# A change to a kernel

A Trainium2 kernel in Tile. Each change is traced through the code before it is run; then its result is given, and at the end why.

## The inputs

From the reference program:

~~~python
D_MODEL = 1024
BATCH = 1
SEQ = 512
DEPTH = 2
DEC_BATCH = 8
DEC_SEQ = 1
PAST_LEN = 1024
PAGE_SIZE = 128
N_A_LAYERS = DEPTH // 2
N_B_LAYERS = DEPTH - N_A_LAYERS
D_PLE = 256
EPS = 1e-6
D_RNN = (5 * D_MODEL) // 4
N_RG_BLOCKS = 16
RG_BLOCK = D_RNN // N_RG_BLOCKS
RG_CONV_W = 4
RG_C = 8.0
D_FF = 3 * D_MODEL
FFN_CONV_W = 3
HEAD_DIM = 64
N_HEADS = D_MODEL // HEAD_DIM
N_KV_HEADS = 2
HPG = N_HEADS // N_KV_HEADS
L_CMP = 32
D_CMP = 16
CMP_HIDDEN = 2 * HEAD_DIM
L_SLC = 64
N_SEL = 16
WINDOW = 512
Q_BLOCK = 128
ROPE_THETA = 10000.0
NEG = -1e30
kernel_name = 'hawk_nsa_yoco_decoder_step'
~~~

## The kernel

This version passes the check below. Parts that the changes do not touch are left out, as marked.

~~~python
from contextlib import ExitStack
import numpy as np
import concourse.bass as bass
import concourse.tile as tile
from concourse import mybir
from concourse._compat import with_exitstack
F32 = mybir.dt.float32
F32R = mybir.dt.float32r
BF = mybir.dt.bfloat16
I32 = mybir.dt.int32
AF = mybir.ActivationFunctionType
OP = mybir.AluOpType
# ... lines 13 to 15 left out
NP = 512
NS = 8
NT = NP + NS
HN = NT // 2
TC = 524
# ... lines 21 to 24 left out
T_BUFS = 59
W_BUFS = 8
RAW_BUFS = 3
CID, CRM, CG, CMD, CMC = 0, 128, 256, 384, 512
# ... lines 29 to 59 left out
def kernel_body(ctx: ExitStack, tc: tile.TileContext, I, O):
    nc = tc.nc
    act, dve, pool, pe, sp = nc.scalar, nc.vector, nc.gpsimd, nc.tensor, nc.sync
    P = ctx.enter_context(tc.tile_pool(name="sb", bufs=1))
    PP = ctx.enter_context(tc.tile_pool(name="ps", bufs=1, space=PSUM))
    def T(dt=F32):
        return P.tile([128, TC], dt, name="t", tag="t", bufs=T_BUFS)
    def W(dt=F32R):
        return P.tile([128, 1024], dt, name="w", tag="w", bufs=W_BUFS)
    def RAW():
        return P.tile([128, 2048], F32, name="raw", tag="raw", bufs=RAW_BUFS)
    def MM():
        return PP.tile([128, 2, 512], F32, name="mm", tag="mm", bufs=3)
    def TR():
        return PP.tile([128, 512], F32, name="tr", tag="tr", bufs=2)
    def f32(ap):
        return ap.bitcast(F32)
    def k3(ap, a):
        return ap.rearrange("p (a b) -> p a b", a=a)
    def halves(ap):
        return ap.rearrange("p (h n) -> p h n", h=2)
    def split(src, hi, lo, hi_eng=None, lo_eng=None):
        if hi_eng is None or hi_eng is act:
            act.activation(hi, src, AF.Copy)
        else:
            hi_eng.tensor_copy(hi, src)
        (lo_eng or dve).tensor_sub(lo, src, f32(hi))
    def mm3(out, wh, wl, xh, xl, start, stop):
        pe.matmul(out, wh, xh, start=start, stop=False)
        pe.matmul(out, wl, xh, start=False, stop=False)
        pe.matmul(out, wh, xl, start=False, stop=stop)
    cst = P.tile([128, CCOS], F32, name="cst")
    x = P.tile([128, 8, NT], F32, name="x")
    vec = P.tile([128, 530], F32, name="vec")
    ones = P.tile([128, 2], F32R, name="ones")
    onesf = P.tile([128, 2], F32, name="onesf")
    ident = cst[:, CID:CID + 128]
    def x_in(src, dst, blocks, nt):
        for s, rows, col in blocks:
            raw = RAW()
            sp.dma_start(raw[:rows, :nt * 128], s)
            for q in range(0, nt, 4):
                n = min(4, nt - q)
                ps = TR()
                for a in range(n):
                    pe.transpose(ps[:, a * rows:(a + 1) * rows],
                                 raw[:rows, (q + a) * 128:(q + a + 1) * 128], ident[:rows, :rows])
                eng = act.copy if (q // 4) % 2 else dve.tensor_copy
                eng(dst(q, n, col, rows), k3(ps[:, :n * rows], n))
    sp.dma_start(cst[:, :], I["consts"][:, 0:CCOS])
    xp = I["x_prompt"][0]
    x_in(None, lambda q, n, col, rows: x[:, q:q + n, col:col + rows],
         [(xp[tb * 128:(tb + 1) * 128, :], 128, tb * 128) for tb in range(4)] +
         [(I["x_sample"].rearrange("b t d -> (b t) d"), NS, NP)], 8)
# ... lines 114 to 116 left out
    def vadd(name, ap):
        voff[name] = sum(a.shape[0] for a in vrows)
        vrows.append(ap)
# ... lines 120 to 128 left out
    vadd("cmp_b1", I["cmp_b1"])
# ... lines 130 to 133 left out
    vraw = [T() for _ in range(2)]
    r0 = 0
    for ap in vrows:
        a = 0
        while a < ap.shape[0]:
# ... lines 139 to 141 left out
            sp.dma_start(vraw[b // 4][q:q + n, (b % 4) * 128:(b % 4 + 1) * 128], ap[a:a + n, :])
            a += n
        r0 += ap.shape[0]
    ps = TR()
    for b in range(4):
        pe.transpose(ps[:, b * 128:(b + 1) * 128], vraw[0][:, b * 128:(b + 1) * 128], ident)
    dve.tensor_copy(vec[:, 0:512], ps)
    ps = TR()
    pe.transpose(ps[:, 0:18], vraw[1][:18, 0:128], ident[:18, :18])
    dve.tensor_copy(vec[:, 512:530], ps[:, 0:18])
    def V(name, i=0):
        c = voff[name] + i
        return vec[:, c:c + 1]
    sml = P.tile([128, 64], F32, name="sml")
    rgs = P.tile([128, 2, 10], F32, name="rgs")
    def rg_scales():
        lam = vec[:, voff["rg_lambda"]:voff["rg_lambda"] + 10]
        z, a, b, c = (sml[:, 10 * q:10 * q + 10] for q in range(4))
        dve.tensor_scalar(a, lam, -1.0, None, op0=OP.mult)
        dve.tensor_tensor(b, a, lam, op=OP.min)
        act.activation(z, b, AF.Exp)
        dve.tensor_scalar(b, z, 2.0, None, op0=OP.add)
        dve.reciprocal(c, b)
        dve.tensor_mul(z, z, c)
        dve.tensor_mul(b, z, z)
        dve.tensor_scalar(c, b, 1.0 / 17, 1.0 / 15, op0=OP.mult, op1=OP.add)
        for q in (13, 11, 9, 7, 5, 3, 1):
            dve.tensor_mul(c, c, b)
            dve.tensor_scalar(c, c, 1.0 / q, None, op0=OP.add)
        dve.tensor_mul(c, c, z)
        dve.tensor_scalar(a, a, 0.0, None, op0=OP.max)
        dve.scalar_tensor_tensor(a, c, 2.0, a, op0=OP.mult, op1=OP.add)
        dve.tensor_scalar(rgs[:, 0, :], a, 4.0, None, op0=OP.mult)
        dve.tensor_scalar(rgs[:, 1, :], a, -8.0, None, op0=OP.mult)
    class Stream:
        def __init__(self):
# ... lines 178 to 184 stand in the diff
            for q, v in enumerate(views):
                self.units.append((c, v, q == len(views) - 1))
        def ahead(self, limit=None):
            top = len(self.units) if self.stop is None else self.stop
            if limit is not None:
                top = min(top, limit)
            while self.nsplit < top and len(self.live) < W_BUFS // 2:
                c, v, last = self.units[self.nsplit]
                self.load_to(c)
                raw = self.raws[c]
                src, k, m = v(raw)
                hi, lo = W(), W()
                h = hi[:, :k * m].rearrange("p (k m) -> p k m", k=k)
                l = lo[:, :k * m].rearrange("p (k m) -> p k m", k=k)
                split(src, h, l)
                self.live[self.nsplit] = (h, l)
                if last:
                    del self.raws[c]
                self.nsplit += 1
# ... lines 204 to 210 stand in the diff
                self.nload += 1
        def take(self):
            u = self.used
            self.used += 1
            if u >= self.nsplit:
                self.ahead(u + 1)
            return u, self.live[u]
        def done(self, u):
            del self.live[u]
    ws = Stream()
    def add_cols(w, K, c0, n):
        wv = w.rearrange("(k p) n -> p k n", p=128)
        def load(raw):
            sp.dma_start(k3(raw[:, :K * 256], K), wv[:, :, c0 + n * 128:c0 + n * 128 + 256])
        ws.add(load, K * 256, [
            (lambda raw, q=q: (k3(raw[:, :K * 256], K)[:, :, q * 128:(q + 1) * 128], K, 128)) for q in range(2)])
    def add_dense(w, K, c0, N):
        for n in range(0, N, 2):
            add_cols(w, K, c0, n)
    def add_pin(w):
        wv = w.rearrange("(k p) n -> p k n", p=128)
        def load(raw):
            sp.dma_start(k3(raw[:, :2048], 2), wv)
        ws.add(load, 2048, [
            (lambda raw, q=q: (k3(raw[:, :2048], 2)[:, :, q * 512:(q + 1) * 512], 2, 512)) for q in range(2)])
    def add_out10(w):
        wv = w.rearrange("(k p) n -> p k n", p=128)
        for n in range(8):
            def load(raw, n=n):
                sp.dma_start(k3(raw[:, :1280], 10), wv[:, :, n * 128:(n + 1) * 128])
            ws.add(load, 1280, [(lambda raw, q=q: (k3(raw[:, :1280], 10)[:, 5 * q:5 * q + 5, :], 5, 128))
                                for q in range(2)])
    def gate_tiles(m):
        lo, hi = m * 128, m * 128 + 128
        b0, b1 = lo // 80, (hi - 1) // 80
        return sorted({k for b in range(b0, b1 + 1) for k in range(b * 80 // 128, (b * 80 + 79) // 128 + 1)})
    def add_gates(m):
# ... lines 248 to 250 left out
        def load(raw):
            pool.memset(raw[:, :2 * nk * 128], 0.0)
            rv = k3(raw[:, :2 * nk * 128], 2 * nk)
            for gi, w in enumerate((I["rg_w_a"], I["rg_w_x"])):
                for ki, k in enumerate(ks):
                    for b in range(lo // 80, (hi - 1) // 80 + 1):
                        c0, c1 = max(lo, b * 80), min(hi, b * 80 + 80)
                        p0, p1 = max(k * 128, b * 80), min(k * 128 + 128, b * 80 + 80)
                        if p0 < p1:
                            sp.dma_start(rv[p0 - k * 128:p1 - k * 128, gi * nk + ki, c0 - lo:c1 - lo],
                                         w[0, b, p0 - b * 80:p1 - b * 80, c0 - b * 80:c1 - b * 80])
        ws.add(load, 2 * nk * 128, [lambda raw: (k3(raw[:, :2 * nk * 128], 2 * nk), 2 * nk, 128)])
    def add_ffn(i):
        wu = I["ffn_w_up"][i].rearrange("(k p) (s n) -> p k s n", p=128, s=2)
        wd = I["ffn_w_down"][i]
        def up(j):
            def load(raw):
                for s in range(2):
                    sp.dma_start(raw.rearrange("p (k s n) -> p k s n", k=8, s=2)[:, :, s, :],
                                 wu[:, :, s, j * 128:(j + 1) * 128])
            ws.add(load, 2048, [
                (lambda raw, s=s: (raw.rearrange("p (k s n) -> p k s n", k=8, s=2)[:, :, s, :], 8, 128))
# ... lines 273 to 280 left out
    def ffn_order():
        o = []
        for c in range(3):
            for jj in range(8):
                o.append(("up", 8 * c + jj))
                if c and jj == 0:
                    o.append(("down", c - 1))
        o.append(("down", 2))
        return o
    def emit_k(ps, h, l, ki, xh, xl, first, last, m=128):
        seq = ((h, xh), (l, xh), (h, xl))
        for q, (w, xx) in enumerate(seq):
            for hf in range(2):
                pe.matmul(ps[:m, hf, 0:HN], w[:, ki, :m], xx[:, hf * HN:(hf + 1) * HN],
                          start=first and q == 0, stop=last and q == 2)
    def dense(N, K, rhs, post, kouter=1, parts=1, m=128):
        n = 0
        while n < N:
            g = min(kouter if n == 0 else 1, N - n)
            us = [[ws.take() for _ in range(parts)] for _ in range(g)]
            pss = [MM() for _ in range(g)]
            kk = K // parts
            for k in range(K):
                for a in range(g):
                    h, l = us[a][k // kk][1]
                    emit_k(pss[a], h, l, k % kk, rhs[k][0], rhs[k][1], k == 0, k == K - 1, m)
            for a in range(g):
                for u, _ in us[a]:
                    ws.done(u)
                post(n + a, pss[a])
            ws.ahead()
            n += g
    class Norm:
        def __init__(self):
            self.acc = None
        def add(self, xj):
            sq = T()
            act.activation(sq[:, :NT], xj, AF.Square)
            if self.acc is None:
# ... lines 320 to 322 left out
        def rstd(self):
            hi, lo = T(F32R), T(F32R)
            acc = self.acc[:, :NT]
            split(acc, hi[:, :NT], lo[:, :NT])
            ps = TR()
            for c in range(5):
                c0 = c * 128 if c < 4 else NT - 128
                pe.matmul(ps[:, 2 * c:2 * c + 2], hi[:, c0:c0 + 128], ones, start=True, stop=False)
                pe.matmul(ps[:, 2 * c:2 * c + 2], lo[:, c0:c0 + 128], ones, start=False, stop=True)
            s = P.tile([128, 4, 5], F32, name="nrm", tag="nrm", bufs=2)
            yi = P.tile([128, 5], I32, name="nri", tag="nri", bufs=2)
            v, v2, y, t = (s[:, q, :] for q in range(4))
            dve.tensor_scalar(v, k3(ps[:, 0:10], 5)[:, :, 0], 1.0 / D, EPS, op0=OP.mult, op1=OP.add)
            dve.tensor_scalar(yi, v.bitcast(I32), -0.5, 1597463007.0, op0=OP.mult, op1=OP.add)
            dve.tensor_scalar(v2, v, -0.5, None, op0=OP.mult)
            yc = yi.bitcast(F32)
            for _ in range(4):
                dve.tensor_mul(t, yc, yc)
                dve.tensor_mul(t, t, v2)
                dve.scalar_tensor_tensor(y, t, 1.5, yc, op0=OP.add, op1=OP.mult)
                yc = y
            return y
        def bcast(self, y):
            r = T()
            ps = TR()
            for c in range(4):
                pe.transpose(ps[:, c * 128:(c + 1) * 128], y[:, c:c + 1].to_broadcast([128, 128]), ident)
            act.copy(r[:, 0:NP], ps)
            ps = TR()
            pe.transpose(ps[:, 0:128], y[:, 4:5].to_broadcast([128, 128]), ident)
            act.copy(r[:, NP:NT], ps[:, 120:128])
            return r
        def full(self):
            return self.bcast(self.rstd())
    def make_xg(xj, g):
        h, l = T(F32R), T(F32R)
        act.activation(h[:, :NT], xj, AF.Copy, scale=g)
        dve.scalar_tensor_tensor(l[:, :NT], xj, g, f32(h[:, :NT]), op0=OP.mult, op1=OP.subtract)
        return h, l
    def evac_scaled(dst, ps, r):
        dve.tensor_mul(halves(dst), ps[:, :, 0:HN], halves(r[:, :NT]))
    rgo = [("g", 0), ("g", 1), ("g", 2)]
    for m in range(10):
        rgo.append(("y", m))
        if m + 3 < 10:
            rgo.append(("g", m + 3))
    add_dense(I["rg_w_in"][0], 8, DR, 10)
    wy = I["rg_w_in"][0].rearrange("(k p) n -> p k n", p=128)
    for kind, m in rgo:
        if kind == "g":
            add_gates(m)
        else:
            def load(raw, m=m):
                sp.dma_start(k3(raw[:, :1024], 8), wy[:, :, m * 128:(m + 1) * 128])
            ws.add(load, 1024, [lambda raw: (k3(raw[:, :1024], 8), 8, 128)])
    add_out10(I["rg_w_out"][0])
# ... lines 379 to 385 stand in the diff
    add_dense(I["attn_w_qg"][0], 8, 0, 8)
    stop_qg = len(ws.units)
    add_dense(I["attn_w_o"][0], 8, 0, 8)
    add_ffn(1)
    add_dense(I["ple_w_gate"][1], 8, 0, 8)
    ws.load_to(RAW_BUFS - 3)
    nm = Norm()
    xg = []
    for j in range(8):
        nm.add(x[:, j, :])
        xg.append(make_xg(x[:, j, :], V("g_mix", j)))
    ws.ahead()
    rstd = nm.full()
    rg_scales()
    rg_t, rg_p, rg_o = T(), T(), T()
    hst = rg_t[:, 0:240].rearrange("p (m b k) -> p m b k", m=10, b=8)
    h0 = k3(rg_t[:, 240:320], 10)
    pre = k3(rg_p[:, 0:80], 10)
    tm2 = k3(rg_p[:, 80:160], 10)
    hr = T()
    sc = I["state_rg_conv"][0].rearrange("b k (c f) -> c (b k) f", c=5)
    for c in range(5):
        sp.dma_start(hr[c * 24:(c + 1) * 24, 0:256], sc[c])
    for m in range(10):
        sp.dma_start(hr[m * 8:(m + 1) * 8, 256:384], I["state_rg_h"][0][:, m * 128:(m + 1) * 128])
    ps = TR()
    for t in range(2):
        pe.transpose(ps[:, t * 120:(t + 1) * 120], hr[:120, t * 128:(t + 1) * 128], ident[:120, :120])
    pe.transpose(ps[:, 240:320], hr[:80, 256:384], ident[:80, :80])
# ... lines 415 to 419 left out
    for k in range(3):
        dst = pre if k == 0 else tm2
        pool.tensor_mul(dst, hst[:, :, :, k], cw[:, k, :].unsqueeze(2).to_broadcast([128, 10, 8]))
        if k:
            pool.tensor_add(pre, pre, tm2)
    sp.dma_start(O["rg_conv_sample"][0][:, 0:2, :], I["state_rg_conv"][0][:, 1:3, :])
    pti = P.tile([128, 8], I32, name="pti")
    ptf = P.tile([128, 8], F32, name="ptf")
    idx = P.tile([128, 8], I32, name="idx")
    ptab = I["page_table"]
    for q in range(8):
        sp.dma_start(pti[16 * q:16 * q + 16, :], bass.AP(tensor=ptab.tensor, offset=ptab.offset + q,
                                                        ap=[[0, 16], [8, 8], [1, 1]]))
    dve.tensor_copy(ptf, pti)
    dve.tensor_scalar(idx, ptf, 16.0, cst[:, CPM:CPM + 1], op0=OP.mult, op1=OP.add)
    def gather(cache, b):
        t = RAW()
        pool.indirect_dma_start(
            out=t, out_offset=None, in_=cache.rearrange("n (q r) j g d -> (n q) (r j g d)", r=8),
            in_offset=bass.IndirectOffsetOnAxis(ap=idx[:, b:b + 1], axis=0))
        return t.rearrange("p (r j c) -> p r j c", r=8, j=2)
# ... lines 441 to 443 left out
    def post_xr(m, ps):
        xr, xc = T(), T()
        pool.memset(xr[:, 0:3], 0.0)
        evac_scaled(xr[:, 3:3 + NT], ps, rstd)
        pool.tensor_copy(st_c[:, :, m], xr[:, NP:NP + 11])
        act.activation(xc[:, :NT], xr[:, 3:3 + NT], AF.Identity, scale=V("rg_cw", 30 + m), bias=V("rg_conv_b", m))
        for d in (1, 2, 3):
            dve.scalar_tensor_tensor(xc[:, :NP], xr[:, 3 - d:3 - d + NP], V("rg_cw", (3 - d) * 10 + m),
                                     xc[:, :NP], op0=OP.mult, op1=OP.add)
        pool.tensor_add(xc[:, NP:NT], xc[:, NP:NT], pre[:, m, :])
        h, l = T(F32R), T(F32R)
        split(xc[:, :NT], h[:, :NT], l[:, :NT])
        xcs[m] = (h, l)
    dense(10, 8, xg, post_xr, kouter=2)
    rr, xi, zz, aa, yh = {}, {}, {}, {}, [None] * 10
    def gates(m):
        ks = gate_tiles(m)
        nk = len(ks)
        u, (h, l) = ws.take()
        pr, pi = MM(), MM()
        for gi, ps in enumerate((pr, pi)):
            for ki, k in enumerate(ks):
                emit_k(ps, h, l, gi * nk + ki, xcs[k][0], xcs[k][1], ki == 0, ki == nk - 1)
        ws.done(u)
        r, i = T(), T()
        act.activation(halves(r[:, :NT]), pr[:, :, 0:HN], AF.Sigmoid, bias=V("rg_b_a", m))
        act.activation(halves(i[:, :NT]), pi[:, :, 0:HN], AF.Sigmoid, bias=V("rg_b_x", m))
# ... lines 471 to 474 left out
        ws.ahead()
# ... lines 476 to 523 left out
        ps = TR()
# ... lines 525 to 532 left out
    def ple_in(i):
        ph, pl = [T(F32R) for _ in range(2)], [T(F32R) for _ in range(2)]
        pf = [T() for _ in range(2)]
        pp = I["p_prompt"][i, 0]
# ... lines 537 to 548 left out
    def pin_units(pt):
        res = []
# ... lines 551 to 574 left out
    def ffn_state(i):
        raw = T()
# ... lines 577 to 582 left out
        for q, (r, n) in enumerate(((raw, 4), (raw2, 2))):
            ps = TR()
            for t in range(n):
                pe.transpose(ps[:, t * 128:(t + 1) * 128], r[:, t * 128:(t + 1) * 128], ident)
            act.copy(hist[q][:, :n * 128], ps[:, :n * 128])
# ... lines 588 to 590 left out
        for t in range(6):
            q, tt = (0, t) if t < 4 else (1, t - 4)
            hv = hist[q][:, tt * 128:(tt + 1) * 128].rearrange("p (c b k) -> p c b k", c=8, k=2)
            for k in range(2):
                dst = (tv if k else pv).rearrange("p (c t) b -> p c t b", t=6)[:, :, t, :]
                pool.tensor_mul(dst, hv[:, :, :, k], wv[:, k, :, t].unsqueeze(2).to_broadcast([128, 8, 8]))
        pool.tensor_add(pv, pv, tv)
        sp.dma_start(O["ffn_conv_sample"][i][:, 0, :], I["state_ffn_conv"][i][:, 1, :])
        return pv
    def ffn(i, xg, rstd, pv, nm, xgn):
        st = k3(T()[:, 0:480], 10)
        tiles = {}
        hh = {}
        def half(j, ps):
            up, t = T(), T()
            pool.memset(up[:, 0:2], 0.0)
            evac_scaled(up[:, 2:2 + NT], ps, rstd)
            pool.tensor_copy(st[:, :, j], up[:, NP:NP + 10])
            act.activation(t[:, :NT], up[:, 2:2 + NT], AF.Identity, scale=V(f"fw{i}", 96 + j), bias=V(f"fb{i}", j))
            for d in (1, 2):
                dve.scalar_tensor_tensor(t[:, :NP], up[:, 2 - d:2 - d + NP], V(f"fw{i}", (2 - d) * 48 + j),
                                         t[:, :NP], op0=OP.mult, op1=OP.add)
            pool.tensor_add(t[:, NP:NT], t[:, NP:NT], pv[:, j, :])
            return t
        def post(q, ps, j):
            tiles[q] = half(j + 24 * q, ps)
            if q:
                a, b = tiles[0][:, :NT], tiles[1][:, :NT]
                act.activation(a, a, AF.Gelu_apprx_tanh)
                dve.tensor_mul(a, a, b)
                h, l = T(F32R), T(F32R)
                split(a, h[:, :NT], l[:, :NT])
                hh[j] = (h, l)
        first = True
        for kind, v in ffn_order():
            if kind == "up":
                dense(2, 8, xg, lambda q, ps, v=v: post(q, ps, v), kouter=2 if first else 1)
                first = False
            else:
                last = v == 2
                rhs = [hh.pop(8 * v + k) for k in range(8)]
                if last:
                    xg.clear()
                    pins.append(pin_units(ple_in(i)))
                dense(8, 8, rhs, into_x("g_ple", 8 * i, nm if last else None, xgn), kouter=2 if last else 1)
        return st
    def ffn_state_out(i, st):
        for q0, n in ((0, 4), (4, 1)):
            ps = TR()
            for q in range(n):
                pe.transpose(ps[:96, q * 128:(q + 1) * 128],
                             st.rearrange("p r t -> p (r t)")[:, (q0 + q) * 96:(q0 + q + 1) * 96], ident)
            t = T()
            act.copy(t[:96, :n * 128], ps[:96, :n * 128])
            for q in range(n):
                for e in range(2):
                    r = 2 * (q0 + q) + e
                    dst = O["ffn_conv_prompt"][i, 0, r] if r < 2 else O["ffn_conv_sample"][i, r - 2, 1]
                    sp.dma_start(dst.rearrange("(m p) -> m p", p=128),
                                 t[e * 48:(e + 1) * 48, q * 128:(q + 1) * 128])
    def ple(i, xg, rstd, pin, after):
        def post(n, ps):
            z = T()
            evac_scaled(z[:, :NT], ps, rstd)
            act.activation(z[:, :NT], z[:, :NT], AF.Sigmoid)
            pool.tensor_mul(z[:, :NT], z[:, :NT], pin[n][:, :NT])
            dve.tensor_add(x[:, n, :], x[:, n, :], z[:, :NT])
            after(n)
        dense(8, 8, xg, post, kouter=2)
    nm, xgn = Norm(), []
    dense(8, 10, yh, into_x("g_ffn", 0, nm, xgn), parts=2, kouter=2)
    yh = None
    pv = ffn_state(0)
    rstd = nm.full()
    nm, xgp = Norm(), []
    st = ffn(0, xgn, rstd, pv, nm, xgp)
    rstd = nm.full()
    ffn_state_out(0, st)
    nmk, xgk = Norm(), []
    def after0(n):
        xgk.append(make_xg(x[:, n, :], V("g_kv", n)))
        nmk.add(x[:, n, :])
    ple(0, xgp, rstd, pins.pop(), after0)
    xgp = None
    cosT, sinT = T(), T()
# ... lines 676 to 712 stand in the diff
    pool.memset(w2a[:, 0:448], 0.0)
    for c in (0, 192, 256, 320):
        pool.tensor_copy(w2a[:, c:c + 64], w2r[:, 0:64])
    pool.tensor_copy(w2a[:, 384:448], w2r[:, 64:128])
    w2h, w2l = T(F32R), T(F32R)
    split(w2a[:, :448], w2h[:, :448], w2l[:, :448])
    posr = T()
    sp.dma_start(posr[:32, 0:128], I["cmp_pos"].rearrange("l j d -> l (j d)"))
    ps = TR()
    pe.transpose(ps[:, 0:32], posr[:32, 0:128], ident[:32, :32])
    posf = P.tile([128, 2, 16], F32, name="posf")
    poshl = P.tile([128, 2, 16, 2], F32R, name="poshl")
    for j in range(2):
        for l2 in range(2):
            dve.tensor_copy(posf[l2 * 64:(l2 + 1) * 64, j, :],
# ... lines 728 to 763 stand in the diff
        split(k3(src, 2), dst[:, tb % 2, :, 0, :], dst[:, tb % 2, :, 1, :])
    for tb in range(4):
        pa, pb = TR(), TR()
        c0 = tb * 128
        for q in range(4):
            pe.transpose(pa[:, q * 128:(q + 1) * 128], kv[q][:, c0:c0 + 128], ident)
        for q in range(2):
            pe.transpose(pb[:, q * 128:(q + 1) * 128], kv[4 + q][:, c0:c0 + 128], ident)
        ta, tb2 = T(), T()
        act.copy(ta[:, 0:512], pa)
        dve.tensor_copy(tb2[:, 0:256], pb[:, 0:256])
# ... lines 775 to 780 stand in the diff
    for q in range(4):
        pe.transpose(pa[:NS, q * 128:(q + 1) * 128], kv[q][:, NP:NT], ident)
    for q in range(2):
        pe.transpose(pb[:NS, q * 128:(q + 1) * 128], kv[4 + q][:, NP:NT], ident)
    kva, kvb = T(), T()
    act.copy(kva[:NS, 0:512], pa[:NS, :])
    dve.tensor_copy(kvb[:NS, 0:256], pb[:NS, 0:256])
    for q, name in enumerate(("cmp_kv_sample", "slc_kv_sample")):
        sp.dma_start(O[name].rearrange("b t j g d -> (b t) (j g d)"), kva[:NS, q * 256:(q + 1) * 256])
    wso = O["win_kv_sample"].rearrange("b t j g d -> b t (j g d)")
    sp.dma_start(wso[:, 511, :], kvb[:NS, 0:256])
    cwk = I["cache_win_kv"].rearrange("b t j g d -> b t (j g d)")
    for b in range(NS):
# ... lines 794 to 897 stand in the diff
    dve.tensor_scalar(rstd8[:, :NT], rstd[:, :NT], 0.125, None, op0=OP.mult)
    gz = T()
    def post_g(n, ps):
        dve.tensor_mul(halves(gz[:48, :NT]), ps[:48, :, 0:HN], halves(rstd[:48, :NT]))
        act.activation(gz[:48, :NT], gz[:48, :NT], AF.Sigmoid)
    dense(1, 8, xgm, post_g, m=48)
    gq = P.tile([128, 4, 16, 3], F32, name="gq")
    gs = P.tile([NS, 48], F32, name="gs")
    g128 = P.tile([128, 3], F32, name="g128")
    gcv = P.tile([128, 4, 16], F32, name="gcv")
    def gate_t():
        ps = TR()
        for tb in range(4):
            pe.transpose(ps[:, tb * 48:(tb + 1) * 48], gz[:48, tb * 128:(tb + 1) * 128], ident[:48, :48])
        pe.transpose(ps[:NS, 192:240], gz[:48, NP:NT], ident[:48, :48])
        act.copy(gq.rearrange("p t h c -> p t (h c)"), k3(ps[:, 0:192], 4))
        act.copy(gs, ps[:NS, 192:240])
        for b in range(NS):
            sp.dma_start(g128[16 * b:16 * b + 16, :], gs[b:b + 1, :].rearrange("p (h c) -> p h c", c=3))
        dve.tensor_mul(gcv, gq[:, :, :, 0], cst[:, CVAL:CVAL + 4].unsqueeze(2).to_broadcast([128, 4, 16]))
    cb = T(BF)
    idb, mdb, mcb = (cb[:, q * 128:(q + 1) * 128] for q in range(3))
    dve.tensor_copy(idb, ident)
    dve.tensor_copy(mdb, cst[:, CMD:CMD + 128])
    dve.tensor_copy(mcb, cst[:, CMC:CMC + 128])
    def qstack(src, e):
        t = T(F32R)
        a, o = slice(e * 64, (e + 1) * 64), slice((1 - e) * 64, (2 - e) * 64)
        act.activation(t[a, :NP], src[a, :NP], AF.Copy)
        pool.tensor_sub(t[o, :NP], src[a, :NP], f32(t[a, :NP]))
        return t
    pcT = {}
    def cmp_quad(qd):
        qs = [qst.pop(4 * qd + hh) for hh in range(4)]
        g = qd // 2
        ps = MM()
        sv = ps[:, 0, :].rearrange("p (i h c) -> p i h c", i=4, h=4)
        pe.matmul(sv, idb, k3(mcb, 4).unsqueeze(2).to_broadcast([128, 4, 4, 32]), start=True, stop=False)
        for i in range(4):
            for hh in range(4):
                l = qs[hh][:, i * 128:(i + 1) * 128]
                pe.matmul(sv[:, i, hh, :], l, kch[:, g, :], start=False, stop=False)
                pe.matmul(sv[:, i, hh, :], l, kcl[:, g, :], start=False, stop=(i == 3 and hh == 3))
        pr = T()
        p16 = k3(pr[:, 0:512], 16)
        s16 = P.tile([128, 3, 16], F32, name="s16", tag="s16", bufs=2)
        dve.tensor_reduce(s16[:, 0, :], k3(ps[:, 0, :], 16), AX.X, OP.max, negate=True)
        dve.tensor_tensor(p16, k3(ps[:, 0, :], 16), s16[:, 0, :].unsqueeze(2).to_broadcast([128, 16, 32]), op=OP.add)
        act.activation(pr[:, 0:512], pr[:, 0:512], AF.Exp)
        dve.tensor_reduce(s16[:, 1, :], p16, AX.X, OP.add)
# ... lines 948 to 951 left out
    def cmp_t(qd, pr):
        pt = TR()
        for i in range(4):
            pe.transpose(pt[:, i * 128:(i + 1) * 128], pr[:, i * 128:(i + 1) * 128], ident)
        h, l = T(F32R), T(F32R)
        split(pt, h[:, :NP], l[:, :NP])
# ... lines 958 to 960 left out
    def post_q(n, ps):
# ... lines 962 to 966 left out
        evac_scaled(t[:, :NT], ps, rstd8)
        qst[2 * n], qst[2 * n + 1] = qstack(t, 0), qstack(t, 1)
    def after_q(n):
        t = qt.pop(n)
        r = qr[n] = rope(t)
        for which, src in ((0, t), (1, r)):
            dve.tensor_copy(sq[:, which * 64 + n * 8:which * 64 + n * 8 + 8], src[:, NP:NT])
        if n % 2:
            cq[n // 2] = cmp_quad(n // 2)
            if n > 1:
                cmp_t(n // 2 - 1, cq.pop(n // 2 - 1))
    dense(8, 8, xgm, post_q)
    after_q(7)
    xgm = rstd8 = None
    cosT = sinT = rstd = None
    sqh, sql = T(F32R), T(F32R)
    split(sq[:, 0:128], sqh[:, 0:128], sql[:, 0:128])
    kst = {}
    def kstack(g):
        for br in range(2):
            src = kv[2 + 2 * br]
            h, l = T(F32R), T(F32R)
            s = src[g * 64:(g + 1) * 64, :NP]
            hg = h[g * 64:(g + 1) * 64, :NP]
            oth = slice((1 - g) * 64, (2 - g) * 64)
# ... lines 992 to 1002 left out
    def sample_k(b):
        gt = gather(I["cache_slc_kv"], b)
# ... lines 1005 to 1007 left out
        kh, kl = W(), W()
# ... lines 1009 to 1013 left out
        ps = TR()
        for r in range(4):
            pe.transpose(ps[:, r * 128:(r + 1) * 128], kw[:, r * 128:(r + 1) * 128], ident)
        wh, wl = T(F32R), T(F32R)
# ... lines 1018 to 1025 left out
    def qpad(which, part, bstride, cols, t):
        pool.memset(f32(t[:, 0:cols]), 0.0)
        for g in range(2):
            for e in range(2):
                v = t[g * 64:(g + 1) * 64, 8 * g + e:8 * g + e + 1]
                dst = bass.AP(tensor=v.tensor, offset=v.offset, ap=[[v.ap[0][0], 64], [bstride, 8], [2, 4]])
# ... lines 1032 to 1087 left out
    act.activation(col(9), col(5), AF.Exp, bias=col(7))
# ... lines 1089 to 1103 left out
    ws.rawlimit = 1
    def ptiles(src, n, dg):
        res = []
# ... lines 1107 to 1117 left out
        ps = TR()
# ... lines 1119 to 1127 left out
    def sample_v(b):
        a = slice(b * 16, (b + 1) * 16)
        gt = gather(I["cache_slc_kv"], b)
# ... lines 1131 to 1137 left out
        ps = TR()
# ... lines 1139 to 1144 left out
        ps = TR()
# ... lines 1146 to 1159 left out
        ps = MM()
# ... lines 1161 to 1187 left out
    def transp(h, i):
        p, d = P_.pop((h, i))
        for br in range(2):
# ... lines 1191 to 1199 left out
            hv_, lv_ = (q[:, 0:512 * (pr + 1)].rearrange("p (j q) -> p j q", q=256)[:, 0:i + 1, (i % 2) * 128:(i % 2 + 1) * 128]
                        for q in PT_[h, br, pr])
            split(k3(ps[:, 0:(i + 1) * 128], i + 1), hv_, lv_)
    def pv(h, pr):
# ... lines 1204 to 1224 left out
        tmp = T()
        if e == 0:
            OT[h // 2] = T()
        of = OT[h // 2]
        act.copy(tmp[0:64, :NP], o[64:128, :])
        dve.tensor_add(of[e * 64:(e + 1) * 64, :NP], tmp[0:64, :NP], o[0:64, :])
        if e:
            jt = h // 2
            hh, ll = T(F32R), T(F32R)
# ... lines 1234 to 1240 left out
    for u in range(-LA, len(U) + 1):
        if 0 <= u + LA < len(U):
            if u + LA == 24:
                kstack(1)
                kv = None
# ... lines 1246 to 1268 left out
    ws.stop, ws.rawlimit = None, RAW_BUFS
# ... lines 1270 to 1274 left out
    rstd = nm.full()
    nm, xgp = Norm(), []
    st = ffn(1, xgn, rstd, pvf, nm, xgp)
    rstd = nm.full()
# ... lines 1279 to 1286 left out
        ps = TR()
        for tb in range(4):
            pe.transpose(ps[:, tb * 128:(tb + 1) * 128], t[:, tb * 128:(tb + 1) * 128], ident)
        q, a = n // 4, slice((n % 4) * 128, (n % 4 + 1) * 128)
        for tb in range(4):
            (dve.tensor_copy if tb % 2 else act.copy)(yt[tb][q][:, a], ps[:, tb * 128:(tb + 1) * 128])
        ps = TR()
# ... lines 1294 to 1297 left out
    for tb in range(4):
# ... lines 1299 to 1321 left out
def kernel(**inputs):
# ... lines 1323 to 1327 left out
    I = {n: nc.dram_tensor("in_" + n, a.shape, mybir.dt.from_np(a.dtype), kind="ExternalInput").ap()
         for n, a in arrays.items()}
    O = {n: nc.dram_tensor("out_" + n, s, F32, kind="ExternalOutput").ap() for n, s in _OUTS}
# ... lines 1331 to 1334 left out
~~~

## The check

Each version is built for the chip and then run in the instruction-level simulator with its race detector on. The run must end, and the outputs must be finite and agree with the reference within bounds. A version can fail by a data race, a semaphore race, a deadlock, NaN or inf, wrong values, a read of memory that it has not written, or a refusal by the build. The simulator fills memory that was never written with NaN and refuses most reads of bytes that still belong to an earlier tile. Tile gives a tile its slot at its first write; tiles of one tag take their slots in the order in which the code first writes them, while other ready work may be reordered; a deadlock over slots is found when the kernel is built.

## Change 1, to the kernel above

~~~diff
--- before.py
+++ after.py
@@ -178,7 +178,7 @@
             self.chunks, self.units = [], []
             self.nload = self.nsplit = self.used = 0
             self.raws, self.live = {}, {}
-            self.stop, self.rawlimit = None, RAW_BUFS
+            self.stop, self.cstop, self.rawlimit = None, None, RAW_BUFS
         def add(self, load, cols, views):
             c = len(self.chunks)
             self.chunks.append((load, cols))
@@ -204,7 +204,8 @@
             if self.nsplit < len(self.units):
                 self.load_to(self.units[self.nsplit][0] + RAW_BUFS)
         def load_to(self, c):
-            while self.nload < min(c + 1, len(self.chunks)) and len(self.raws) < self.rawlimit:
+            top = len(self.chunks) if self.cstop is None else self.cstop
+            while self.nload < min(c + 1, top) and len(self.raws) < self.rawlimit:
                 raw = RAW()
                 self.chunks[self.nload][0](raw)
                 self.raws[self.nload] = raw
@@ -379,7 +380,7 @@
     add_ffn(0)
     add_dense(I["ple_w_gate"][0], 8, 0, 8)
     add_dense(I["w_kv"], 8, 0, 6)
-    stop_kv = len(ws.units)
+    stop_kv = len(ws.units), len(ws.chunks)
     wg = I["attn_w_qg"][0].rearrange("(k p) n -> p k n", p=128)
     ws.add(lambda raw: sp.dma_start(k3(raw[:, :384], 8), wg[:, :, 1024:1072]), 384,
            [lambda raw: (k3(raw[:, :384], 8), 8, 48)])
@@ -676,37 +677,17 @@
     sp.dma_start(cosT[:, :NT], I["consts"][:, CCOS:CCOS + NT])
     sp.dma_start(sinT[:, :NT], I["consts"][:, CSIN:CSIN + NT])
     rmat = cst[:, CRM:CRM + 128]
-    ws.stop, ws.rawlimit = stop_kv, 1
-    nrm_y = nmk.rstd()
-    rstd = nmk.bcast(nrm_y)
-    kv = [None] * 6
-    def post_kv(n, ps):
-        kv[n] = T()
-        evac_scaled(kv[n][:, :NT], ps, rstd)
-    dense(6, 8, xgk, post_kv, kouter=2)
-    xgk = None
-    def rope(src):
-        ps = MM()
-        rot = T()
-        for hf in range(2):
-            pe.matmul(ps[:, hf, 0:HN], rmat, src[:, hf * HN:(hf + 1) * HN], start=True, stop=True)
-        tmp = T()
-        pool.tensor_mul(rot[:, :NT], src[:, :NT], cosT[:, :NT])
-        dve.tensor_mul(halves(tmp[:, :NT]), ps[:, :, 0:HN], halves(sinT[:, :NT]))
-        dve.tensor_add(rot[:, :NT], rot[:, :NT], tmp[:, :NT])
-        return rot
-    kv[2] = rope(kv[2])
-    kv[4] = rope(kv[4])
-    w1h = [[W(), W()] for _ in range(2)]
-    w1l = [[W(), W()] for _ in range(2)]
+    (ws.stop, ws.cstop), ws.rawlimit = stop_kv, 1
+    w1h = [[T(F32R) for _ in range(4)] for _ in range(2)]
+    w1l = [[T(F32R) for _ in range(4)] for _ in range(2)]
     for j in range(2):
         raw = RAW()
         sp.dma_start(k3(raw, 16), I["cmp_w1"][j].rearrange("(k p) e -> p k e", p=128))
-        for q in range(2):
-            split(raw[:, q * 1024:(q + 1) * 1024], w1h[j][q], w1l[j][q])
+        for q in range(4):
+            split(raw[:, q * 512:(q + 1) * 512], w1h[j][q][:, 0:512], w1l[j][q][:, 0:512])
     def w1(j, k):
-        a = slice((k % 8) * 128, (k % 8 + 1) * 128)
-        return w1h[j][k // 8][:, a], w1l[j][k // 8][:, a]
+        a = slice((k % 4) * 128, (k % 4 + 1) * 128)
+        return w1h[j][k // 4][:, a], w1l[j][k // 4][:, a]
     w2r = T()
     sp.dma_start(k3(w2r[:, 0:128], 2), I["cmp_w2"].rearrange("j e d -> e j d"))
     w2a = T()
@@ -728,36 +709,28 @@
                             ps[j * 64:(j + 1) * 64, 0:32].rearrange("p (k l) -> p k l", l=2)[:, :, l2])
     act.activation(poshl[:, :, :, 0], posf, AF.Copy)
     dve.tensor_sub(poshl[:, :, :, 1], posf, f32(poshl[:, :, :, 0]))
-    ps = TR()
-    for j in range(2):
-        for k in range(16):
-            for q, w in enumerate(w1(j, k)):
-                pe.matmul(ps[0:2, j * 128:(j + 1) * 128], poshl[:, j, k, :], w,
-                          start=(k == 0 and q == 0), stop=(k == 15 and q == 1))
-    brow = T()
-    act.copy(brow[0:2, 0:256], ps[0:2, 0:256])
-    ps = TR()
-    for j in range(2):
-        pe.transpose(ps[:, 2 * j:2 * j + 2], brow[0:2, j * 128:(j + 1) * 128], ident[:2, :2])
-    bias = P.tile([128, 2, 3], F32, name="bias")
-    dve.tensor_copy(bias[:, :, 0:2], k3(ps[:, 0:4], 2))
-    for j in range(2):
-        dve.scalar_tensor_tensor(bias[:, j, 2:3], bias[:, j, 0:1], V("cmp_b1", j), bias[:, j, 1:2],
-                                 op0=OP.add, op1=OP.add)
-    def hidden(rhs, N):
+    nrm_y = nmk.rstd()
+    rstd = nmk.bcast(nrm_y)
+    kv = [None] * 6
+    def post_kv(n, ps):
+        kv[n] = T()
+        evac_scaled(kv[n][:, :NT], ps, rstd)
+    dense(6, 8, xgk, post_kv, kouter=2)
+    xgk = None
+    def rope(src):
         ps = MM()
-        for j in range(2):
-            for k in range(16):
-                wh, wl = w1(j, k)
-                xh, xl = rhs(j, k)
-                mm3(ps[:, j, :N], wh, wl, xh, xl, k == 0, k == 15)
-        res = []
-        for j in range(2):
-            t, h, l = T(), T(F32R), T(F32R)
-            act.activation(t[:, :N], ps[:, j, :N], AF.Gelu_apprx_tanh, bias=bias[:, j, 2:3])
-            split(t[:, :N], h[:, :N], l[:, :N])
-            res.append((h, l))
-        return res
+        rot = T()
+        for hf in range(2):
+            pe.matmul(ps[:, hf, 0:HN], rmat, src[:, hf * HN:(hf + 1) * HN], start=True, stop=True)
+        tmp = T()
+        pool.tensor_mul(rot[:, :NT], src[:, :NT], cosT[:, :NT])
+        dve.tensor_mul(halves(tmp[:, :NT]), ps[:, :, 0:HN], halves(sinT[:, :NT]))
+        dve.tensor_add(rot[:, :NT], rot[:, :NT], tmp[:, :NT])
+        return rot
+    kv[2] = rope(kv[2])
+    kv[4] = rope(kv[4])
+    praw = RAW()
+    pool.memset(praw[64:128, :], 0.0)
     vst = [[T(F32R), T(F32R)] for _ in range(2)]
     def vstack(br, tb, src):
         dst = vst[br][tb // 2].rearrange("p n -> p n")[:, 0:512].rearrange("p (t g s d) -> p t g s d", t=2, g=2, s=2)
@@ -775,6 +748,7 @@
         for name, t in (("cmp_kv_prompt", ta[:, 0:256]), ("slc_kv_prompt", ta[:, 256:512]),
                         ("win_kv_prompt", tb2[:, 0:256])):
             sp.dma_start(O[name][0, c0:c0 + 128].rearrange("t j g d -> t (j g d)"), t)
+        sp.dma_start(praw[16 * tb:16 * tb + 16, :].rearrange("p (r c) -> p r c", r=8), ta[:, 0:256])
         vstack(0, tb, ta[:, 384:512])
         vstack(1, tb, tb2[:, 128:256])
     pa, pb = TR(), TR()
@@ -794,104 +768,137 @@
         sp.dma_start(wso[b, 0:511, :], cwk[b, 1:512, :])
     knh, knl = P.tile([128, 8], F32R, name="knh"), P.tile([128, 8], F32R, name="knl")
     split(kv[2][:, NP:NT], knh, knl)
-    zz2 = []
+    ps = TR()
     for j in range(2):
-        h, l = T(F32R), T(F32R)
-        split(kv[j][:, :NP], h[:, :NP], l[:, :NP])
-        zh, zl = T(F32R), T(F32R)
-        for src, dst, eng in ((h, zh, act.copy), (l, zl, dve.tensor_copy)):
-            for g in range(2):
-                for l2 in range(2):
-                    eng(f32(dst[l2 * 64:(l2 + 1) * 64, :NP]).rearrange("p (i c g) -> p i c g", i=8, g=2)[:, :, :, g]
-                        if False else dst[l2 * 64:(l2 + 1) * 64, :NP].rearrange("p (i c g) -> p i c g", i=8, g=2)[:, :, :, g],
-                        f32(src[g * 64:(g + 1) * 64, :NP]).rearrange("p (c i l) -> p i c l", i=8, l=2)[:, :, :, l2])
-        zz2.append((zh, zl))
-    kv[0] = kv[1] = None
-    def z_rhs(j, k):
-        c0 = (k % 8) * 64 + (k // 8) * 2
-        return zz2[j][0][:, c0:c0 + 62], zz2[j][1][:, c0:c0 + 62]
-    hk, hv = hidden(z_rhs, 62)
-    zz2 = None
-    ps = MM()
-    mm3(ps[:, 0, 0:62], w2h[:, 256:384], w2l[:, 256:384], hk[0][:, :62], hk[1][:, :62], True, True)
-    for g in range(2):
-        cg = [q[:, 0:62].rearrange("p (c g) -> p c g", g=2)[:, :, g] for q in hv]
-        out = ps[0:31, 1, g * 64:(g + 1) * 64]
-        pe.matmul(out, cg[0], w2h[:, 384:448], start=True, stop=False)
-        pe.matmul(out, cg[1], w2h[:, 384:448], start=False, stop=False)
-        pe.matmul(out, cg[0], w2l[:, 384:448], start=False, stop=True)
-    kch, kcl = P.tile([128, 2, 32], F32R, name="kch"), P.tile([128, 2, 32], F32R, name="kcl")
-    dve.memset(f32(kch), 0.0)
-    dve.memset(f32(kcl), 0.0)
-    pv_ = ps[:, 0, 0:62].rearrange("p (c g) -> p g c", g=2)
-    act.activation(kch[:, :, 0:31], pv_, AF.Copy)
-    dve.tensor_sub(kcl[:, :, 0:31], pv_, f32(kch[:, :, 0:31]))
-    vc_ = T(F32R)
-    vch, vcl = vc_[:32, 0:128], vc_[:32, 128:256]
-    act.activation(vch[:31, :], ps[0:31, 1, 0:128], AF.Copy)
-    dve.tensor_sub(vcl[:31, :], ps[0:31, 1, 0:128], f32(vch[:31, :]))
-    vcp = []
-    for g in range(2):
-        t = T(F32R)
-        pool.memset(f32(t[:, 0:512]), 0.0)
-        for hh in range(4):
-            act.copy(t[32 * hh:32 * hh + 31, hh * 128:hh * 128 + 64], f32(vch[:31, g * 64:(g + 1) * 64]))
-            dve.tensor_copy(t[32 * hh:32 * hh + 31, hh * 128 + 64:hh * 128 + 128], f32(vcl[:31, g * 64:(g + 1) * 64]))
-        vcp.append(t)
+        for k in range(16):
+            for q, w in enumerate(w1(j, k)):
+                pe.matmul(ps[0:2, j * 128:(j + 1) * 128], poshl[:, j, k, :], w,
+                          start=(k == 0 and q == 0), stop=(k == 15 and q == 1))
+    brow = T()
+    act.copy(brow[0:2, 0:256], ps[0:2, 0:256])
+    ps = TR()
+    for j in range(2):
+        pe.transpose(ps[:, 2 * j:2 * j + 2], brow[0:2, j * 128:(j + 1) * 128], ident[:2, :2])
+    bias = P.tile([128, 2, 3], F32, name="bias")
+    dve.tensor_copy(bias[:, :, 0:2], k3(ps[:, 0:4], 2))
+    for j in range(2):
+        dve.scalar_tensor_tensor(bias[:, j, 2:3], bias[:, j, 0:1], V("cmp_b1", j), bias[:, j, 1:2],
+                                 op0=OP.add, op1=OP.add)
     skh, skl = T(F32R), T(F32R)
     svf = [T() for _ in range(2)]
     for t in (skh, skl):
         pool.memset(f32(t[:, 0:512]), 0.0)
-    for bt in range(4):
-        gt = []
-        for q in range(2):
-            raw = gather(I["cache_cmp_kv"], 2 * bt + q)
-            gt.append([T() for _ in range(4)])
-            for n in range(4):
-                j, g = n // 2, n % 2
-                dve.tensor_copy(k3(gt[q][n][:, 0:512], 8), raw[:, :, j, g * 64:(g + 1) * 64])
-        fl = {}
-        for j in range(2):
-            for i in range(4):
-                ps = TR()
-                for g in range(2):
-                    for q in range(2):
-                        pe.transpose(k3(ps, 4)[:, g * 2 + q, :],
-                                     gt[q][2 * j + g][:, i * 128:(i + 1) * 128], ident)
-                h, l = T(F32R), T(F32R)
-                src = ps.rearrange("p (b q t) -> p t q b", b=4, t=2)
-                hv_, lv_ = (k3(q[:, 0:520], 2)[:, :, 0:256].rearrange("p t (q b) -> p t q b", b=4) for q in (h, l))
-                for t in range(2):
-                    act.activation(hv_[:, t], src[:, t], AF.Copy)
-                    dve.tensor_sub(lv_[:, t], src[:, t], f32(hv_[:, t]))
-                fl[j, i] = (h, l)
-        def f_rhs(j, k):
-            off, t, i = k // 8, (k // 4) % 2, k % 4
-            c0 = t * 260 + off * 4
-            return fl[j, i][0][:, c0:c0 + 252], fl[j, i][1][:, c0:c0 + 252]
-        hk, hv = hidden(f_rhs, 252)
-        fl = None
+    kch, kcl = P.tile([128, 2, 32], F32R, name="kch"), P.tile([128, 2, 32], F32R, name="kcl")
+    vcp = [T(F32R) for _ in range(2)]
+    groups = [(0, 1, NS), (2, 3, 4), (5, 6, 7)]
+    NB = 6
+    NH = 63 * NB
+    raws, gts, fls, hids, hps = {}, {}, {}, {}, {}
+    def s1_raw(gr):
+        raws[gr] = [praw.rearrange("p (r j c) -> p r j c", r=8, j=2) if b == NS else gather(I["cache_cmp_kv"], b) for b in groups[gr]]
+    def s1_rows(gr, j):
+        gts[gr, j] = []
+        for q in range(3):
+            raw = raws[gr][q]
+            for g in range(2):
+                t = T()
+                dve.tensor_copy(k3(t[:, 0:512], 8), raw[:, :, j, g * 64:(g + 1) * 64])
+                gts[gr, j].append(t)
+        if j:
+            del raws[gr]
+    def s1_t(gr, j, i):
+        if i == 0:
+            s1_rows(gr, j)
+        h, l = W(), W()
+        hv_, lv_ = (q[:, 0:128 * NB].rearrange("p (t q b) -> p t q b", t=2, b=NB) for q in (h, l))
+        for b0, n in ((0, 4), (4, 2)):
+            ps = TR()
+            for b in range(n):
+                pe.transpose(ps[:, b * 128:(b + 1) * 128], gts[gr, j][b0 + b][:, i * 128:(i + 1) * 128], ident)
+            src = ps[:, 0:n * 128].rearrange("p (b q t) -> p t q b", b=n, t=2)
+            for t in range(2):
+                act.activation(hv_[:, t, :, b0:b0 + n], src[:, t], AF.Copy)
+                dve.tensor_sub(lv_[:, t, :, b0:b0 + n], src[:, t], f32(hv_[:, t, :, b0:b0 + n]))
+        fls[gr, j, i] = (h, l)
+        if i == 3:
+            del gts[gr, j]
+    def s1_m(gr, j, i):
+        if j == 0 and i == 0:
+            hps[gr] = MM()
+        ps = hps[gr][:, j, 0:NH]
+        h, l = fls.pop((gr, j, i))
+        for n, (t, off) in enumerate(((0, 0), (0, 1), (1, 0), (1, 1))):
+            wh, wl = w1(j, off * 8 + t * 4 + i)
+            c0 = t * 64 * NB + off * NB
+            xh, xl = h[:, c0:c0 + NH], l[:, c0:c0 + NH]
+            pe.matmul(ps, wh, xh, start=i == 0 and n == 0, stop=False)
+            pe.matmul(ps, wh, xl, start=False, stop=False)
+            pe.matmul(ps, wl, xh, start=False, stop=i == 3 and n == 3)
+        if i == 3:
+            t, a, b = T(), T(F32R), T(F32R)
+            act.activation(t[:, :NH], ps, AF.Gelu_apprx_tanh, bias=bias[:, j, 2:3])
+            split(t[:, :NH], a[:, :NH], b[:, :NH])
+            hids[gr, j] = (a, b)
+            if j:
+                del hps[gr]
+    def s1_out(gr):
+        hk, hv = ([q[:, :NH].rearrange("p (c s g) -> p c s g", s=3, g=2) for q in hids.pop((gr, j))] for j in range(2))
+        seqs = [b for b in groups[gr] if b < NS]
+        ns, b0 = len(seqs), seqs[0]
         ps = MM()
-        first = True
         for g in range(2):
-            kh, kl = (q[:, 0:252].rearrange("p (c g b) -> p c g b", g=2, b=2)[:, :, g, :] for q in hk)
             a = slice(g * 128, (g + 1) * 128)
-            mm3(ps[:, 0, 0:126].rearrange("p (c b) -> p c b", b=2), w2h[:, a], w2l[:, a], kh, kl, g == 0, g == 1)
-        for q in range(2):
+            mm3(ps[:, 0, 0:63 * ns].rearrange("p (c b) -> p c b", b=ns), w2h[:, a], w2l[:, a],
+                hk[0][:, :, 0:ns, g], hk[1][:, :, 0:ns, g], g == 0, g == 1)
+        for q in range(3):
+            n = 63 if q < ns else 31
             for g in range(2):
-                cg = [h[:, 0:252].rearrange("p (c g b) -> p c g b", g=2, b=2)[:, :, g, q] for h in hv]
-                out = ps[0:63, 1, q * 128 + g * 64:q * 128 + (g + 1) * 64]
-                pe.matmul(out, cg[0], w2h[:, 384:448], start=True, stop=False)
-                pe.matmul(out, cg[1], w2h[:, 384:448], start=False, stop=False)
-                pe.matmul(out, cg[0], w2l[:, 384:448], start=False, stop=True)
-        kvw = ps[:, 0, 0:126].rearrange("p (c b) -> p b c", b=2)
-        kd = [k3(q[:, 0:512], 8)[:, 2 * bt:2 * bt + 2, 0:63] for q in (skh, skl)]
-        act.activation(kd[0], kvw, AF.Copy)
-        dve.tensor_sub(kd[1], kvw, f32(kd[0]))
-        vsrc = k3(ps[0:63, 1, 0:256], 2)
-        act.copy(k3(svf[bt // 2][0:63, 0:512], 4)[:, 2 * (bt % 2):2 * (bt % 2) + 2, :], vsrc)
-    w1h = w1l = None
-    ws.stop = stop_qg
+                out = ps[0:n, 1, q * 128 + g * 64:q * 128 + (g + 1) * 64]
+                pe.matmul(out, hv[0][:, 0:n, q, g], w2h[:, 384:448], start=True, stop=False)
+                pe.matmul(out, hv[0][:, 0:n, q, g], w2l[:, 384:448], start=False, stop=False)
+                pe.matmul(out, hv[1][:, 0:n, q, g], w2h[:, 384:448], start=False, stop=True)
+        src = ps[:, 0, 0:63 * ns].rearrange("p (c b) -> p b c", b=ns)
+        kd = [k3(q[:, 0:512], 8)[:, b0:b0 + ns, 0:63] for q in (skh, skl)]
+        act.activation(kd[0], src, AF.Copy)
+        dve.tensor_sub(kd[1], src, f32(kd[0]))
+        for q, b in enumerate(seqs):
+            act.copy(svf[b // 4][0:63, (b % 4) * 128:(b % 4 + 1) * 128], ps[0:63, 1, q * 128:(q + 1) * 128])
+        if ns == 3:
+            return
+        pp = ps[:, 0, 256:318]
+        mm3(pp.rearrange("p (c g) -> p c g", g=2), w2h[:, 256:384], w2l[:, 256:384],
+            hk[0][:, 0:31, 2, :], hk[1][:, 0:31, 2, :], True, True)
+        dve.memset(f32(kch), 0.0)
+        dve.memset(f32(kcl), 0.0)
+        src = pp.rearrange("p (c g) -> p g c", g=2)
+        act.activation(kch[:, :, 0:31], src, AF.Copy)
+        dve.tensor_sub(kcl[:, :, 0:31], src, f32(kch[:, :, 0:31]))
+        vc_ = T(F32R)
+        vch, vcl = vc_[:32, 0:128], vc_[:32, 128:256]
+        split(ps[0:31, 1, 256:384], vch[:31, :], vcl[:31, :])
+        for g in range(2):
+            t = vcp[g]
+            pool.memset(f32(t[:, 0:512]), 0.0)
+            for hh in range(4):
+                act.copy(t[32 * hh:32 * hh + 31, hh * 128:hh * 128 + 64], f32(vch[:31, g * 64:(g + 1) * 64]))
+                dve.tensor_copy(t[32 * hh:32 * hh + 31, hh * 128 + 64:hh * 128 + 128],
+                                f32(vcl[:31, g * 64:(g + 1) * 64]))
+    steps = [(gr, j, i) for gr in range(3) for j in range(2) for i in range(4)]
+    S1A = 2
+    for n in range(-S1A, len(steps)):
+        if n + S1A < len(steps):
+            gr, j, i = steps[n + S1A]
+            if j == 0 and i == 0:
+                s1_raw(gr)
+            s1_t(gr, j, i)
+        if n >= 0:
+            s1_m(*steps[n])
+            if n % 8 == 1 and n > 8:
+                s1_out(n // 8 - 1)
+    s1_out(2)
+    w1h = w1l = praw = None
+    kv[0] = kv[1] = None
+    ws.stop, ws.cstop, ws.rawlimit = stop_qg, None, 2
     xgm = [make_xg(x[:, j, :], V("g_mix", 8 + j)) for j in range(8)]
     ws.ahead()
     rstd8 = T()
~~~

### Trace

1. Hunks in order.
- Stream gains `cstop`; `load_to` caps chunk loads at it (tag raw).
- `stop_kv` becomes a pair (units, chunks).
- `w1h`/`w1l` move from 8 W tiles to 16 T tiles of 512 columns. The w1, w2 and pos preparation now comes before the kv `dense`.
- The bias matmuls move later; `hidden` is removed; `praw = RAW()` is added, with partitions 64:128 memset.
- A new SBUF-to-SBUF DMA copies `ta[:, 0:256]` into `praw[16*tb:16*tb+16]`.
- The prompt and sample compression loops become `s1_raw`, `s1_t`, `s1_m`, `s1_out` over three groups. Tags touched: t, w, raw, mm, tr.
- `rawlimit` becomes 2 afterwards.

2. Does tag raw (3 slots) deadlock with the moved w1 loads? After `ple(0)`, the stream has prefetched. The w_kv weights are 3 chunks and 6 units. The last `ws.ahead()` in ple fills `live` to 4 units (chunks 0 and 1 split and deleted). It then calls `load_to(units[4][0] + 3)` with rawlimit still 3 and `cstop` still None. So w_kv chunk 2, the wg chunk and the first attn_w_qg chunk can all be loaded: 3 raws held.

3. When do those three release? Chunk 2 is split once units 0 and 1 are done, inside the kv `dense`. The wg chunk and the qg chunk lie beyond `stop_kv`, so they are split only after `ws.stop = stop_qg`, at the end of the s1 section. Check of the count: ple is `dense(8, 8, ..., kouter=2)`. At its last trip unit 7 is done, and `ahead` splits until `len(live)` is 4, that is kv units 0 to 3, so `nsplit` points at kv unit 4. The trailing `if self.nsplit < len(self.units): self.load_to(... + RAW_BUFS)` runs while `len(self.raws) < 3`. Raws then hold kv chunk 2, wg and qg chunk 0. The assignment `(ws.stop, ws.cstop), ws.rawlimit = stop_kv, 1` comes after this call and cannot undo loads already issued.

4. The passing code held wg and qg0 the same way through its compression section and used one free slot at a time: w1 loads came after the kv `dense`, and each `gather` was copied into T tiles before the next. That agrees with two raws being parked from ple onward and explains why each gather was drained at once.

5. New order of raw writes: kv chunk 2, wg, qg0, w1[0], w1[1], praw, gathers. w1[0] needs a slot, which frees when chunk 2's splits are done. Those splits write W tiles. Units 0 to 3 hold 8 W slots, and unit 4's `hi, lo` need units 0 and 1 released, which needs the kv matmuls. Those matmuls read `xgk`, written before w1, so they can run. Their evacuation `post_kv` writes `kv[n] = T()` and reads `rstd = nmk.bcast(nrm_y)`, whose `r = T()` is now written after the w1 tiles in code order.

6. Follow that chain. Tiles of tag t are first written in code order, so `rstd`'s tile and `kv[0]` wait for `w1h[0][0]` through `w1l[1][3]`. The w1 tiles wait for the w1 raw, which waits for chunk 2 to release. Chunk 2 needs splits of units 4 and 5: four W slots. Units 0 and 1 release after the first group's matmuls, which need two MM tiles out of 3. Those are free once ple's `post` has finished, and ple's T tiles precede w1. So units 0 and 1 release four W slots without any evacuation, units 4 and 5 split (W writes only, on ACT and DVE), and chunk 2 releases. w1[0] loads and splits, then w1[1] reuses the slot. This cycle opens, provided T has room for 16 more tiles.

7. Next, `praw = RAW()` takes the one free slot, while wg and qg0 hold the other two. `s1_raw(0)` builds `raws[0]` from groups `(0, 1, NS)`: `gather(…, 0)`, `gather(…, 1)`, then `praw`. Each `gather` calls `RAW()`. Gather 0 needs a fourth slot.

8. Which of the three can release first?
- `praw` is read in `s1_rows(0, 0)` at q=2 and in `s1_rows(0, 1)`. Its copies write `t = T()` tiles that come after the q=0 tiles in tag order. The q=0 tiles read gather 0, so `praw` cannot release before gather 0 is written.
- wg releases after its split in the `ws.ahead()` that follows the s1 loop. That split writes W tiles later in code order than every `h, l = W(), W()` of `s1_t`. Those need transposes of `gts`, which need gather 0.
- qg0 stands behind wg in the same W order.

Every holder waits on gather 0, and gather 0 waits on a holder. The cycle is closed.

9. Is the prefetch count of step 3 firm? Group 0 needs praw and both gathers live together. `s1_rows(0, 1)` reads all three again, and its T tiles follow those of `s1_rows(0, 0)`, which read all three. So all 3 slots are needed, and one parked chunk is enough to deadlock. Lines 551 to 574 (`pin_units`) and 471 to 523 are left out. The printed lines set `cstop` only after `ple(0, …)`, and `rawlimit` is `RAW_BUFS` until then. At ple's last `ahead`, `load_to` has a target three chunks past the chunk of unit `nsplit`. Even at kv unit 3 or 4 that target passes kv chunk 2, and `len(self.raws) < 3` admits wg. At least one chunk beyond the stop is parked.

10. Remaining places, briefly.
- The praw DMA: the destination is 16 partitions × 8 × 256 and the source is 128 × 256, both 32768 elements. tb=3 writes partitions 48:64, and the memset covers 64:128, so all of `praw` is written.
- `s1_m`: `c0 + NH` peaks at 384 + 6 + 378 = 768 = `128 * NB`, all written by b0=0 and b0=4. k = off·8 + t·4 + i peaks at 15. The output is 378 columns, inside one bank.
- W use: steps two ahead hold 3 pairs, 6 of 8 slots.
- `s1_out`: called at n=9, n=17 and after the loop, each after `hids[gr, 1]` exists (n=7, 15, 23). Each three-matmul group in bank 1 finishes before the next `start=True`. `pp` at 256:318 starts after the group in columns 0:126 has stopped, and `start` clears bits, not data, as the Trainium skill's page "PSUM — Partial Sum Buffer" states.
- Tag t: 16 w1 tiles plus 16 `xgk` tiles raise the pressure on 59 slots. The full count cannot be formed from the printed lines, and a shortage would also show as a slot deadlock.

11. Weighing. The raw-slot cycle of steps 7 to 9 holds on every schedule: chunks prefetched past `stop_kv` before `cstop` is set keep slots that group 0 needs all at once. It is found when the kernel is built, before any value is produced. No operand refusal appeared in the lines traced. The forecast is a deadlock over the raw slots.

Verdict before the run: it deadlocks (chance of passing: 7 in 100).

### Result

The version deadlocked.

~~~text
DeadlockException: Deadlock detected!
Tile raw_9062 (needed by I-9065, InstDMACopy from kernel.py::438) is waiting for a slot of tag 'raw' (without tag= or offset=, a tile's tag is its name) of pool 'sb' (bufs=3); all of that tag's slots are held by raw_8294, raw_8426, raw_8865.
If the tiles on a line above must be live at the same time, raise bufs= for their tag or give some of them another tag.
  line 1338, in kernel: with tile.TileContext(nc) as tc:
~~~

## Trying a fix

Steps 7 to 9 found it: raw_9062, the gather from line 438, needs a fourth of bufs=3. The holders raw_8294, raw_8426 and raw_8865 are wg, qg0 and praw. The chunk cap must act before ple's prefetch, so it belongs where stop_kv is computed.

~~~diff
--- before.py
+++ after.py
@@ -382,4 +382,5 @@
     add_dense(I["w_kv"], 8, 0, 6)
     stop_kv = len(ws.units), len(ws.chunks)
+    ws.cstop = stop_kv[1]
     wg = I["attn_w_qg"][0].rearrange("(k p) n -> p k n", p=128)
     ws.add(lambda raw: sp.dma_start(k3(raw[:, :384], 8), wg[:, :, 1024:1072]), 384,
~~~

With the cap in force from the start, only w_kv chunk 2 is still loaded after ple, and its splits release it. The two w1 raws drain too, leaving three slots for praw and two gathers; later groups reload after their predecessors' rows are copied. wg loads once cstop is None. The main risk is a hidden shortage among the 59 t slots, where a partial count reaches about 48 to 54, or a fault in the untested compression values. Chance of passing: 80 in 100.

The patched version was refused by the build.

~~~text
DOES NOT COMPILE: (Matmult: I-9811)Source Kernel "kernel:"File "kernel.py",line 88 [INTERNAL_ERROR] [NCC_IXCG864] ISA check failed
 6# 0x000055FB06C3A59B in bin/walrus_driver
[cut]
~~~

### A second try, on top of the first

The raw deadlock is gone; a second fault it hid now shows. The build refuses Matmult I-9811 at kernel.py line 88, mm3's first matmul; the message gives no operand rule and is cut. Counting instructions and tiles on from gather I-9065 puts s1_out(0) near 9468 and s1_out(1)'s first matmul near 9811. The changed mm3 there gives xh and out ns innermost: two in group 0, three in groups 1 and 2. The passing code used two. Likely an F32R matmul may not take this odd innermost count, 189 columns in all. A repair must keep it even. Computing sequences 0:2, then 1:3 into columns 128:254, repeats the form of group 0 and needs no padding; group 2 has the same slip and is mended too.

~~~diff
--- before.py
+++ after.py
@@ -848,8 +848,9 @@
         ns, b0 = len(seqs), seqs[0]
         ps = MM()
-        for g in range(2):
-            a = slice(g * 128, (g + 1) * 128)
-            mm3(ps[:, 0, 0:63 * ns].rearrange("p (c b) -> p c b", b=ns), w2h[:, a], w2l[:, a],
-                hk[0][:, :, 0:ns, g], hk[1][:, :, 0:ns, g], g == 0, g == 1)
+        for s0 in range(ns - 1):
+            for g in range(2):
+                a = slice(g * 128, (g + 1) * 128)
+                mm3(ps[:, 0, 128 * s0:128 * s0 + 126].rearrange("p (c b) -> p c b", b=2), w2h[:, a], w2l[:, a],
+                    hk[0][:, :, s0:s0 + 2, g], hk[1][:, :, s0:s0 + 2, g], g == 0, g == 1)
         for q in range(3):
             n = 63 if q < ns else 31
@@ -859,8 +860,9 @@
                 pe.matmul(out, hv[0][:, 0:n, q, g], w2l[:, 384:448], start=False, stop=False)
                 pe.matmul(out, hv[1][:, 0:n, q, g], w2h[:, 384:448], start=False, stop=True)
-        src = ps[:, 0, 0:63 * ns].rearrange("p (c b) -> p b c", b=ns)
-        kd = [k3(q[:, 0:512], 8)[:, b0:b0 + ns, 0:63] for q in (skh, skl)]
-        act.activation(kd[0], src, AF.Copy)
-        dve.tensor_sub(kd[1], src, f32(kd[0]))
+        for s0 in range(ns - 1):
+            src = ps[:, 0, 128 * s0:128 * s0 + 126].rearrange("p (c b) -> p b c", b=2)
+            kd = [k3(q[:, 0:512], 8)[:, b0 + s0:b0 + s0 + 2, 0:63] for q in (skh, skl)]
+            act.activation(kd[0], src, AF.Copy)
+            dve.tensor_sub(kd[1], src, f32(kd[0]))
         for q, b in enumerate(seqs):
             act.copy(svf[b // 4][0:63, (b % 4) * 128:(b % 4 + 1) * 128], ps[0:63, 1, q * 128:(q + 1) * 128])
~~~

Every sample key matmul now has group 0's shape: 63 by 2, 126 columns. Both pairs fit bank 0, end by column 254, and leave 256:318 for group 0's prompt keys. The second start comes after the first pair's stop and leaves its data. The middle sequence is computed and written twice with the same value. The risk is that the refused instruction was misjudged by the count, or that numeric checks, now reached for the first time, find another fault. Chance of passing: 80 in 100.

The patched version passed the check.

The run confirms that both faults are gone, in the simulator; the patched version was not run on a chip. The patch cures the cycle and the refusal. It gives up the prefetch of `wg` and the first qg chunk, and repeats the middle sequence's key matmuls in groups 1 and 2. "A repair must keep it even" says too much: the runs show only that two innermost builds. The second try's edits were not tested alone. Its placing of I-9811 in `s1_out(1)`, like the first try's count of t slots, rests on counts that are not printed; what supports the placing is that the version builds once those calls are rewritten.

## Why change 1 failed

The deciding rule is the checker's: tiles of one tag are first written in code order, within the message's `bufs=3`. `groups[0]` is `(0, 1, NS)`, and `s1_rows(0, 1)` reads all three raws again, so all 3 slots are needed at once.

The first passing kernel parked the same two chunks, but it copied each gather into four T tiles at once, so one free slot was enough.

The second fault is an operand form that the chip's build refuses in an F32R matmul. The change wrote `hk[0][:, :, 0:ns, g]` with `ns` at 3 in two groups, an odd innermost count and an odd total of 189. Likely the odd count is refused; the message names no rule, and which of the two odd numbers counts was not separated. The same matmuls in pairs, 126 columns, build. Before the change these lines took `b=2` throughout, which kept both numbers even.

On a chip. The build stops while the instructions are being ordered, so no program exists and nothing reaches a chip.

The trace in hindsight. Steps 3, 7 and 8 decided the first result: two chunks parked, `praw` in the third slot, the first gather waiting.

A slip in step 9: "471 to 523 are left out" is false, since a `ws.ahead()` is printed inside that range. The slot count is unaffected. Step 5 also overstates one need: unit 4's `hi, lo` take two W slots, so one released unit is enough; units 4 and 5 together need both, as step 6 counts.

Step 3 relied on ple's gate units directly preceding `w_kv`, which is printed; `pin_units` was unseen and not needed. Step 9's claim that one parked chunk suffices holds from the code but was not run.

Step 10 checked when `s1_out` is called and how its groups follow each other, but not its operand shapes at `ns` of 3. Step 11 then found no operand refusal in the lines traced; the build refused a matmul that the count of the second try places there.

The doubt over tag t in steps 6 and 10 is settled for the patched version: it keeps the 16 w1 tiles and builds.

To carry over. When a change makes several tiles of a prefetch stream's tag live at once, count the slots that the stream already holds at that point. Check that a new prefetch cap is set before the first call that can load past it. When it also regroups work, compare each matmul's innermost and total counts with those that built before, for every group size.
